# A change to a kernel

A Trainium2 kernel in raw Bass. Each change is traced through the code before it is run; then its result is given, and at the end why.

## The inputs

From the reference program:

~~~python
D_MODEL = 1024
BATCH = 1
SEQ = 256
DEPTH = 2
DEC_BATCH = 1
DEC_SEQ = 32
PAST_LEN = 512
CHUNK = 64
HEAD_DIM = 64
A_HEADS = 4
IDX_HEADS = 8
IDX_DIM = 32
TOPK_MAX = 256
B_GROUPS = 4
B_CHUNK = 128
C_HEADS = 4
D_HEADS = 4
BRANCH_WIDTH = 4 * HEAD_DIM
N_BRANCH = 4
D_FF = 2816
CONV_W = 3
Q_BLOCK = 128
ROPE_THETA = 10000.0
EPS = 1e-6
F_BIAS_INIT = 2.0
IN_SIZES = (A_HEADS * HEAD_DIM, A_HEADS * HEAD_DIM, A_HEADS * HEAD_DIM,
            IDX_HEADS * IDX_DIM, IDX_DIM, IDX_HEADS,
            B_GROUPS * HEAD_DIM, B_GROUPS * HEAD_DIM,
            C_HEADS * HEAD_DIM, C_HEADS * HEAD_DIM, C_HEADS * HEAD_DIM, C_HEADS,
            D_HEADS * HEAD_DIM, D_HEADS * HEAD_DIM, D_HEADS * HEAD_DIM)
IN_COLS = sum(IN_SIZES)
kernel_name = 'hybrid_streaming_encoder_step'
~~~

The reference program's inputs, by name, type and shape:

~~~text
x_prompt: float32 [1, 256, 1024]
x_sample: float32 [1, 32, 1024]
cache_a_k: float32 [2, 1, 512, 4, 64]
cache_a_v: float32 [2, 1, 512, 4, 64]
cache_a_kidx: float32 [2, 1, 512, 32]
cache_c_k: float32 [2, 1, 512, 4, 64]
cache_c_v: float32 [2, 1, 512, 4, 64]
cache_c_logf: float32 [2, 1, 512, 4]
cache_d_k: float32 [2, 1, 512, 4, 64]
cache_d_v: float32 [2, 1, 512, 4, 64]
state_ffn_conv: float32 [2, 1, 2, 5632]
c_prompt: float32 [1, 1024]
c_sample: float32 [1, 1024]
norm1_g: float32 [2, 1024]
norm2_g: float32 [2, 1024]
w_mod: float32 [2, 1024, 6144]
b_mod: float32 [2, 6144]
w_in: float32 [2, 1024, 3116]
f_bias: float32 [2, 4]
lnv_g: float32 [2, 256]
lnv_b: float32 [2, 256]
w_spatial: float32 [2, 4, 128, 128]
b_spatial: float32 [2, 4, 128]
w_branch: float32 [2, 4, 256, 1024]
w_gate: float32 [2, 1024, 4096]
b_gate: float32 [2, 4096]
w_out: float32 [2, 1024, 1024]
w_up: float32 [2, 1024, 5632]
w_conv: float32 [2, 3, 5632]
b_conv: float32 [2, 5632]
w_down: float32 [2, 2816, 1024]
final_g: float32 [1024]
~~~

## The kernel

This version passes the check below. Parts that the changes do not touch are left out, as marked.

~~~python
from contextlib import ExitStack
import concourse.bass as bass
from concourse import mybir
F32 = mybir.dt.float32
F32R = mybir.dt.float32r
ALU = mybir.AluOpType
ACT = mybir.ActivationFunctionType
X = mybir.AxisListType.X
P = 128
DM = 1024
DEPTH = 2
TP, TS = 256, 32
T = TP + TS
PAST = 512
# ... lines 15 to 19 left out
KT = DM // P
# ... lines 21 to 36 left out
PIECE = 1024
NMOD = 48
# ... lines 39 to 41 left out
MOD_BLOCKS = NMOD // 4
Q_IN, Q_GATE, Q_BRANCH, Q_OUT, Q_UP = 0, 26, 58, 66, 74
# ... lines 44 to 65 left out
OUT_TILE = TURN0[-1]
DOWN_TILE = OUT_TILE + KT
# ... lines 68 to 80 left out
def parts_of(q):
    if not NIN <= q < Q_OUT:
        return [(("piece", q), 0, KT, 0)]
    parts = []
# ... lines 85 to 99 left out
AHEAD = 3
NI, NU = 6, 4
C_ID, C_ONE = 0, P
# ... lines 103 to 112 left out
NCONST = C_HALF + 2
# ... lines 114 to 123 left out
CC = T + 2
GAP = 2 + TP
UPB, SILB, PRODB = 0, 4, 6
def encoder(nc, x_fm, mod_first, mod_vecs, c_fm, stream, vecs, consts, final_g, keys_t, vals, kidx_t, logf_past, w_sp_t,
            y_fm, o_proj, o_ki, o_vb, o_logf, o_conv):
    with ExitStack() as ctx:
        top = [0]
        def place(name, shape, dt, at=None):
# ... lines 132 to 145 left out
        cst, _, _ = place("cst", [P, NCONST], F32)
        vec, _, _ = place("vec", [P, NVEC], F32)
        x, _, _ = place("x", [P, KT, T], F32)
        work, work_at, _ = place("work", [P, KT, T], F32)
        hh, _, _ = place("hh", [P, KT, CC], F32R)
        hl, _, _ = place("hl", [P, KT, CC], F32R)
        oh, _, _ = place("oh", [P, KT, CC], F32R)
# ... lines 153 to 169 left out
        at = [gates_at]
# ... lines 171 to 200 left out
        mod, _, _ = place("mod", [P, NMOD, 2], F32)
        mvec, _, _ = place("mvec", [P, DEPTH * NMV], F32)
        norm_a, _, _ = place("norm_a", [P, 2, KT, 2], F32)
        d_new, _, _ = place("d_new", [TS, 2, P], F32, at=kix_at)
        tail, _, _ = place("tail", [P, 2 * FT, 2, 2], F32)
        fg, _, _ = place("fg", [P, KT], F32)
        rstd, _, _ = place("rstd", [P, T], F32)
        shifts, _, _ = place("shifts", [P, NI, 2], F32)
        ctx.enter_context(nc.sbuf_tensor("fence", [P, top[0] - base + 64], mybir.dt.uint8))
        ps = ctx.enter_context(nc.psum_tensor("ps", [P, 8, 512], F32))
# ... lines 211 to 214 left out
        def signal(name, n):
            per_layer[name] = n
            return sem(name)
        raw_loaded = [sem(f"raw_loaded{s}") for s in range(RING)]
        bank_free = [sem(f"bank_free{b}") for b in range(2)]
        TILES2 = (DOWN_TILE + KT) // 2
# ... lines 221 to 240 left out
        squared = signal("squared", 2 * KT)
        squares_added = signal("squares_added", 2 * KT)
        sums_ready = signal("sums_ready", 2)
        rstd_guess = signal("rstd_guess", 2)
        x_scaled = signal("x_scaled", 2 * KT)
# ... lines 246 to 252 stand in the diff
        up_scaled = signal("up_scaled", NU)
        up_shifted = signal("up_shifted", NU)
        swapped = signal("swapped", 7)
# ... lines 256 to 319 left out
        y_ready = sem("y_ready")
# ... lines 321 to 326 left out
        def upto(l, signal, k=None):
            n = per_layer[signal.name]
            return l * n + ((n if k is None else k) + start_at.get(signal.name, 0))
        def taken(l, tiles):
            return l * TILES2 + (tiles + 1)
# ... lines 332 to 356 left out
        def _(sp):
# ... lines 358 to 364 left out
            sp.dma_start(cst[:, 0:EARLY_CONST], consts[:, 0:EARLY_CONST]).then_inc(start_loaded, 16)
            sp.dma_start(mvec[:], mod_vecs[:, 0:DEPTH * NMV]).then_inc(start_loaded, 16)
            load_first(8, MOD_A)
            for l in range(DEPTH):
# ... lines 369 to 387 left out
                if l == 0:
                    sp.dma_start(cst[:, EARLY_CONST:], consts[:, EARLY_CONST:]).then_inc(consts_loaded, 16)
                    sp.dma_start(fg[:], final_g).then_inc(consts_loaded, 16)
                sp.wait_ge(bank_free[0], taken(l, 0))
                sp.wait_ge(bank_free[1], taken(l, 0))
# ... lines 393 to 437 left out
                        t = stores[q - first_store]
                        sp.dma_start(o_proj[l, q - first_store], proj[:, t:t + 2, :]).then_inc(proj_stored, 16)
                split_rounds(Q_OUT // 2, NSPLIT // 2, NMOD)
# ... lines 441 to 447 stand in the diff
            sp.wait_ge(tail_stored, DEPTH * 16 + 1)
        @block.gpsimd
        def _(pool):
            for s in (*bank_free, lo_ready, piece_done, tail_stored):
                pool.sem_inc(s, 1)
            for l in range(DEPTH):
# ... lines 454 to 465 left out
                def norm_low(n, a=0, b=KT):
                    high, dst, src, w = (hh, hl, work, T) if n == 1 else (oh, ol, hup, CC)
                    for k in range(a, b):
                        pool.wait_ge(hh_ready, upto(l, hh_ready, (n - 1) * KT + k + 1))
                        nc.gpsimd.tensor_tensor(dst[:, k, 0:w], src[:, k, :], high[:, k, 0:w].bitcast(F32),
                                                ALU.subtract).then_inc(hl_ready, 1)
                def lows_and_norm(q, n, steps):
                    for pieces, a, b in steps:
                        lows(q, q + pieces)
                        q += pieces
                        norm_low(n, a, b)
                        pool.sem_inc(settled, 1)
                    return q
                if l == 0:
                    pool.wait_ge(hl_ready, upto(l, hl_ready, KT))
                    q = Q_IN + 2
# ... lines 482 to 488 stand in the diff
            mm = nc.tensor.matmul
            ident = cst[:, C_ID:C_ID + P]
            def turn(out, in_):
                k = in_.shape[0]
                return mm(out, in_, ident[0:k, 0:k], start=True, stop=True, is_transpose=True)
            def mod_quad(bank, j, half, pieces):
                for g in range(4):
                    at = 32 * (4 * half + g)
                    i = mm(ps[32 * g:32 * g + 32, bank, :], cpad[:, at + 30 - 2 * j:at + 62 - 2 * j],
# ... lines 498 to 500 left out
            def mod_turn(bank, blocks, taken_rows):
                pe.wait_ge(rows_taken, taken_rows)
                for m in range(4):
                    i = mm(ps[:, bank, m * 32:m * 32 + 2 * blocks], mod_rows[:, m * P:(m + 1) * P],
                           sel[:, 0:2 * blocks], start=True, stop=True, skip_group_check=True)
                i.then_inc(rows_turned, 1)
            def sum_squares(l, n):
                pe.wait_ge(squares_added, upto(l, squares_added, (n - 1) * KT))
                mm(ps[:, 7, 0:T], cst[:, C_ONE:C_ONE + P], work[:, 0, :], start=True, stop=True).then_inc(sums_ready, 1)
            pe.wait_ge(c_sig, 1)
            for n in range(MOD_A_PAIRS):
                if n == 5:
                    pe.wait_ge(start_loaded, 16 * 2)
                    sum_squares(0, 1)
# ... lines 515 to 517 left out
            for l in range(DEPTH):
# ... lines 519 to 525 left out
                def product(out, slot, wcols, terms, ready=None, before=0):
                    n = len(terms)
                    for i, (k, high, low) in enumerate(terms):
# ... lines 529 to 533 left out
                        last = mm(out, wlo[:, slot, a:b], high, start=False, stop=(i == n - 1 and wcols[3]))
# ... lines 535 to 544 left out
                def mixer_tile(n, out, terms, ready=None):
                    for i, (high, low) in enumerate(terms):
# ... lines 547 to 554 left out
                        last = mm(out, wlo[:, slot, w], high, start=False, stop=(i == len(terms) - 1))
                    last.then_inc(piece_done, 1)
                pe.wait_ge(mod_ready, upto(l, mod_ready, 0))
                pe.sem_inc(settled, 1)
                def swap(n):
# ... lines 560 to 562 left out
                    pe.wait_ge(bank_free[t % 2], taken(l, t // 2 + 1))
# ... lines 564 to 570 left out
                    mm(ps[:, SWAP_BANK[n], 0:T], cst[:, perm:perm + P], proj[:, t, :], start=True, stop=True).then_inc(swapped, 1)
# ... lines 572 to 769 left out
                def branch_tile(q):
# ... lines 771 to 774 left out
                    if j < 0:
                        pe.wait_ge(bank_free[TURN0[q] % 2], taken(l, TURN0[q] // 2))
# ... lines 777 to 784 left out
                for q, tile in enumerate(TILES):
# ... lines 786 to 792 left out
                    if l == 0 and t == 0:
                        pe.wait_ge(lo_ready, upto(l, lo_ready, 2))
                        for b in range(2):
                            pe.wait_ge(bank_free[b], taken(l, 0))
# ... lines 797 to 803 left out
                    if l and t < NI:
                        pe.wait_ge(lo_ready, upto(l, lo_ready, q + 1))
                        pe.wait_ge(bank_free[t % 2], taken(l, t // 2))
# ... lines 807 to 812 left out
                    else:
                        pe.wait_ge(bank_free[TURN0[q] % 2], taken(l, TURN0[q] // 2))
# ... lines 815 to 820 left out
                    if t == 6:
                        pe.wait_ge(bank_free[MISC % 2], taken(l, MISC // 2 + 1))
# ... lines 823 to 829 left out
                    if t == 8:
                        pe.wait_ge(w_read, upto(l, w_read))
                        mm(ps[:, 7, 32:32 + IH], cst[0:TS, C_REP:C_REP + P], small[0:TS, 32:40], start=True, stop=True).then_inc(w_spread, 1)
# ... lines 833 to 846 left out
                    if t == 20:
                        pe.wait_ge(kv_d_loaded, upto(l, kv_d_loaded))
                        pe.wait_ge(scored, upto(l, scored))
                        pe.wait_ge(bank_free[0], taken(l, NIN // 2 - 5))
                        pe.wait_ge(bank_free[1], taken(l, NIN // 2 - 5))
# ... lines 852 to 893 left out
                for m in range(KT):
                    t = OUT_TILE + m
                    pe.wait_ge(lo_ready, upto(l, lo_ready, Q_OUT + m + 1))
                    pe.wait_ge(bank_free[t % 2], taken(l, t // 2))
                    product(ps[:, t % 2, 0:T], slot_for(l, Q_OUT + m), (1, 0, True, True), merged_terms,
                            merged_l if m == 0 else None).then_inc(piece_done, 1)
                def up_piece(slot, q, bank, convolved_tiles, ready=None):
                    pe.wait_ge(lo_ready, upto(l, lo_ready, q + 1))
                    if convolved_tiles is not None:
                        pe.wait_ge(convolved, upto(l, convolved, convolved_tiles))
                    product(ps[:, bank, 2:2 + CC], slot, (1, 0, True, True), up_terms, ready, KT).then_inc(piece_done, 1)
                for j in range(NU):
                    pe.wait_ge(lo_ready, upto(l, lo_ready, Q_UP + j + 1))
                    o = ps[:, up_bank(j), 2:2 + CC]
                    if j == 0:
                        pe.wait_ge(pads_ready, upto(l, pads_ready, 1))
                        i = first_tile(o, slot_for(l, Q_UP), 2)
                    else:
                        i = product(o, slot_for(l, Q_UP + j), (1, 0, True, True), u_terms[2])
                    i.then_inc(piece_done, 1)
                pe.wait_ge(pads_ready, upto(l, pads_ready, 2))
                for j in range(4):
                    up_piece(slot_for(l, Q_UP + j), Q_UP + 4 + j, UPB + j, j + 1 if j >= 2 else None, hl_ready if j == 0 else None)
                with pe.Fori(0, 2 * FT // 4 - 2) as r:
                    for j in range(4):
                        up_piece(slot_for(l, Q_UP + j), r * 4 + (Q_UP + 8 + j), UPB + j, r * 4 + (j + 5))
                pe.wait_ge(convolved, upto(l, convolved, 2 * FT - 2))
                pe.sem_inc(settled, 1)
                for m in range(KT):
                    k0 = 0
                    t = DOWN_TILE + m
                    pe.wait_ge(bank_free[t % 2], taken(l, t // 2))
                    for c in range(3):
                        n = 3 * m + c
                        pe.wait_ge(lo_ready, upto(l, lo_ready, Q_DOWN + n + 1))
                        if m == 0:
                            pe.wait_ge(fal_ready, upto(l, fal_ready, k0 + DOWN_SPLIT[c]))
# ... lines 931 to 937 stand in the diff
            eps = cst[:, C_EPS:C_EPS + 1]
            def exp_and_log():
                nc.scalar.preload_act_table_set("natural_log_exp_and_others")
            exp_and_log()
            act.wait_ge(c_loaded, 16)
            A(cmod[:, :, 2:4], cmod[:, :, 0:2], ACT.Exp, scale=-1.0).then_inc(c_exp, 1)
            act.wait_ge(x_loaded, 16)
            for k in range(KT):
                A(work[:, k, :] if k else ps[:, 7, 0:T], x[:, k, :], ACT.Square).then_inc(squared, 1)
            act.wait_ge(start_loaded, 16 * 2)
            count = [0]
            for l in range(DEPTH):
                def in_order(ins, at=0):
                    count[0] += 1
                    ins.then_inc(act_own, 1)
                    act.wait_ge(act_own, count[0] + at)
                def high(q):
                    slot = slot_for(l, q)
                    act.wait_ge(raw_loaded[slot], loaded(l, q))
                    if l or q >= RING:
                        act.wait_ge(piece_done, upto(l, piece_done, done(q - RING)))
                    else:
                        act.wait_ge(piece_done, upto(l, piece_done, 0))
                    A(whi[:, slot, :], raw[:, slot, :], ACT.Copy).then_inc(hi_ready, 1)
                def high_in_loop(r, q, k, step):
# ... lines 963 to 965 left out
                    A(whi[:, slot, :], raw[:, slot, :], ACT.Copy).then_inc(hi_ready, 1)
                def split_pieces(a, b):
                    for q in range(a, b):
                        if q + AHEAD < NSPLIT + (AHEAD if l + 1 < DEPTH else 0):
                            high(q + AHEAD)
# ... lines 971 to 992 stand in the diff
                    A(rstd[:], rstd[:], ACT.Exp, scale=-0.5).then_inc(rstd_guess, 1)
                def norm_high(n, a, b):
                    h, src, w = (hh, work, T) if n == 1 else (oh, hup, CC)
                    for k in range(a, b):
                        act.wait_ge(h_scaled, upto(l, h_scaled, (n - 1) * KT + k + 1))
                        A(h[:, k, 0:w], src[:, k, :], ACT.Copy).then_inc(hh_ready, 1)
                def take_scaled(t):
                    act.wait_ge(in_scaled, upto(l - 1, in_scaled, t + 1))
                    for g, (a, b, c) in enumerate(((0, TP, 0), (TP, T, TP + 2))):
                        i = A(proj[:, t, a:b], ps[:, t % 2, c:c + b - a], ACT.Identity, scale=cst[:, C_QS + t:C_QS + t + 1],
                              bias=shifts[:, t, g:g + 1])
                    i.then_inc(bank_free[t % 2], 1)
                if l == 0:
                    root(1)
                    for q in range(AHEAD):
                        high(q)
                    norm_high(1, 0, KT)
                else:
                    high(AHEAD)
                    root(1)
                    high(AHEAD + 1)
                    for t in range(NI):
                        take_scaled(t)
                        if t + 2 < NI:
                            high(AHEAD + t + 2)
                        norm_high(1, *IN_CHUNKS[t])
                def take_proj(t, bank):
                    act.wait_ge(piece_done, upto(l, piece_done, t + 1))
                    A(proj[:, t, :], ps[:, bank, 0:T], ACT.Copy, scale=cst[:, C_QS + t:C_QS + t + 1]).then_inc(bank_free[bank], 1)
                def take_gate(q, b, m):
# ... lines 1023 to 1026 left out
                    elif g >= GB:
                        n = TURN0[branch_no(g - GB)]
                        act.wait_ge(bank_free[n % 2], taken(l, n // 2 + 1))
                    v = V_GATE + KT * BRANCHES[b] + m
                    A(gb[:, g % GB, :], ps[:, t % 2, 0:T], ACT.Sigmoid if g in DIRECT else ACT.Identity,
                      bias=vec[:, v:v + 1]).then_inc(bank_free[t % 2], 1)
                def sigmoid(a, b):
                    for g in (b - 2, b - 1):
                        n = TURN0[gate_no(g)]
                        act.wait_ge(bank_free[n % 2], taken(l, n // 2 + 1))
# ... lines 1037 to 1040 left out
                def rows_out(sample_bank, taken_out):
                    A(vt[:, 0:2, :], ps[:, 4, :].rearrange("p (c n) -> p c n", c=2), ACT.Copy)
                    A(vt[0:TS, 2, :], ps[0:TS, sample_bank, 0:256], ACT.Copy).then_inc(taken_out, 1)
# ... lines 1044 to 1062 left out
                def take_out(j, t):
                    A(oh[:, t, 0:T], ps[:, 6 + j, 0:T], ACT.Copy).then_inc(oh_ready, 1)
# ... lines 1065 to 1114 left out
                def merged_high(m):
                    act.wait_ge(merged, upto(l, merged, m + 1))
                    A(oh[:, MERGED_AT[m], 0:T], ps[:, branch_bank(branch_no(KT * (NB - 1) + m)), 0:T], ACT.Copy).then_inc(merged_h, 1)
                for q, tile in enumerate(TILES):
# ... lines 1119 to 1133 left out
                    if t == 8:
                        act.wait_ge(bank_free[0], taken(l, (BV + 2) // 2))
                        act.wait_ge(bank_free[1], taken(l, (BV + 2) // 2))
                        A(proj[:, BU:BU + 4, :], proj[:, BU:BU + 4, :], ACT.Gelu_apprx_tanh).then_inc(gelued, 1)
                        exp_and_log()
                    if t == 12:
                        act.wait_ge(centred, upto(l, centred))
                        A(scr[:], proj[:, BV:BV + 2, :], ACT.Square).then_inc(centred_squared, 1)
                    if t == 13:
                        act.wait_ge(var_ready, upto(l, var_ready))
                        in_order(A(rstd[:], ps[:, 7, 0:T], ACT.Ln, scale=1.0 / 256, bias=eps))
                        A(rstd[:], rstd[:], ACT.Exp, scale=-0.5).then_inc(b_guess, 1)
# ... lines 1146 to 1181 left out
                    if t in (34, 44):
                        exp_and_log()
# ... lines 1184 to 1189 left out
                    if t == 33:
                        act.wait_ge(f_ready, upto(l, f_ready))
                    if tile[0] == "in":
                        if l == 0 or t >= NI:
# ... lines 1194 to 1208 stand in the diff
                    act.wait_ge(up_scaled, upto(l, up_scaled, j + 1))
                    for g, (a, n) in enumerate(((2, TP), (4 + TP, TS))):
                        o = ps[:, up_bank(j), a:a + n]
                        i = A(o, o, ACT.Identity, bias=shifts[:, j, g:g + 1])
# ... lines 1213 to 1220 stand in the diff
                    if r is None and p == 0:
                        shift_up(3)
                    if r is not None or p >= 1:
                        silu(p - 1, 1 - odd)
                    up_tile(p, odd, 1, r)
                    if r is not None or p >= 1:
# ... lines 1227 to 1237 stand in the diff
                        (lambda base: slice(p + base, p + base + 1))
                    if g == 1 and (r is not None or p >= 2):
                        act.wait_ge(product_ready, upto(l, product_ready, p - 1))
                    act.wait_ge(state_in, upto(l, state_in, p * 2 + (g + 1)))
                    bank = up_bank(u) if r is None and p == 0 else UPB + u
                    A(conv[:, u, :], ps[:, bank, 2:2 + CC], ACT.Identity, scale=vec[:, at(V_CONV + 2 * 2 * FT + g * FT)],
                      bias=vec[:, at(V_CB + g * FT)])
                    ends = ps[:, bank:bank + 1, TP:TP + 68].rearrange("p o (s c) -> p o s c", s=2)[:, :, :, 0:2]
                    A(tail[:, at(g * FT)], ends, ACT.Copy).then_inc(tap_ready, 1)
# ... lines 1247 to 1251 left out
                def product_high(p, odd):
                    act.wait_ge(product_ready, upto(l, product_ready, p + 1))
                    A(fah[:, bass.ds(p, 1), :] if not isinstance(p, int) else fah[:, p:p + 1, :],
                            ps[:, PRODB + odd:PRODB + odd + 1, 0:CC], ACT.Copy).then_inc(fah_ready, 1)
# ... lines 1256 to 1263 left out
                silu(FT - 1, 1)
                product_high(FT - 1, 1)
                exp_and_log()
                act.wait_ge(fal_ready, upto(l, fal_ready))
# ... lines 1268 to 1277 stand in the diff
                        square_down(m - 1)
                    split_pieces(Q_DOWN + 3 * m + 2, Q_DOWN + 3 * m + 3)
                square_down(KT - 1)
            act.wait_ge(sums_ready, upto(DEPTH, sums_ready, 1))
            A(rstd[:], ps[:, 7, 0:T], ACT.Ln, scale=1.0 / DM, bias=eps).then_inc(fin[2], 1)
            act.wait_ge(fin[2], 1)
            A(rstd[:], rstd[:], ACT.Exp, scale=-0.5).then_inc(fin[3], 1)
        @block.vector
        def _(dve):
# ... lines 1287 to 1290 left out
            V.tensor_scalar(cs, cs, 1.0, None, ALU.add).then_inc(c_ready, 1)
# ... lines 1292 to 1294 left out
            V.tensor_tensor(cpad[:].rearrange("p (k n) -> p k n", n=32)[:, 0:KT, 30:32], cs, cmod[:, :, 0:2], ALU.mult).then_inc(c_sig, 1)
            def newton(link, n):
                y, v = rstd[:], ps[:, 7, 0:T]
                link(V.scalar_tensor_tensor(v, v, n * EPS, y, ALU.add, ALU.mult))
                link(V.scalar_tensor_tensor(v, v, -0.5 / n, y, ALU.mult, ALU.mult))
                link(V.scalar_tensor_tensor(y, v, 1.5, y, ALU.add, ALU.mult))
            def add_square(l, n, k):
                at = (n - 2) * KT + k + 1
                dve.wait_ge(squared, upto(l, squared, at))
                if k == 0:
# ... lines 1305 to 1311 stand in the diff
                V.tensor_copy(mod_rows[:], ps[:, bank, :]).then_inc(rows_taken, 1)
            def mod_add(bank, turned_rows, m0, blocks, at):
                dve.wait_ge(rows_turned, turned_rows)
                for m in range(4):
                    tiles = slice(m0 + m, m0 + 4 * blocks, 4)
                    i = V.tensor_tensor(mod[:, tiles, :],
                                        ps[:, bank, m * 32:m * 32 + 2 * blocks].rearrange("p (j g) -> p j g", g=2),
                                        mvec[:, at + m:at + 4 * blocks:4].unsqueeze(2).broadcast_to([P, blocks, 2]), ALU.add)
                i.then_inc(mod_ready, 1)
            def norm_scale(link, n, scale_at, g_at):
                link(V.tensor_scalar(norm_a[:, n], mod[:, scale_at:scale_at + KT, :], 1.0, None, ALU.add))
                link(V.tensor_tensor(norm_a[:, n], norm_a[:, n], mvec[:, g_at].unsqueeze(2).broadcast_to([P, KT, 2]), ALU.mult))
            dve.wait_ge(start_loaded, 16 * 2)
            quarter = lambda g: cst[:, C_ID + 32 * g:C_ID + 32 * g + 32]
            V.tensor_tensor(sel[:], quarter(0), quarter(1), ALU.add).then_inc(c_ready, 1)
            for g in (2, 3):
                dve.wait_ge(c_ready, g + 2)
                V.tensor_tensor(sel[:], sel[:], quarter(g), ALU.add).then_inc(c_ready, 1)
            V.tensor_reduce(quarters[:], cst[:, C_ID:C_ID + P].rearrange("p (g n) -> p g n", g=4), X, ALU.add).then_inc(c_ready, 1)
# ... lines 1331 to 1340 left out
            for k in range(KT):
                V.tensor_tensor(work[:, k, :], x[:, k, :], rstd[:], ALU.mult).then_inc(x_scaled, 1)
# ... lines 1343 to 1350 left out
            for l in range(DEPTH):
                def in_order(ins, at=0):
                    count[0] += 1
                    ins.then_inc(dve_own, 1)
                    dve.wait_ge(dve_own, count[0] + at)
                def affine(n, k, scaled):
                    for g, (a, b) in enumerate(((0, TP), (TP, T))):
                        o = work[:, k, a:b] if n == 1 else hup[:, k, a + 2 * g:b + 2 * g]
                        i = V.tensor_scalar(o, scaled[:, a:b], norm_a[:, n - 1, k, g:g + 1],
                                            mod[:, 24 * (n - 1) + k, g:g + 1], ALU.mult, ALU.add)
                    i.then_inc(h_scaled, 1)
                def normed(n, a, b):
                    half = [ps[:, bank, 2:2 + T] for bank in (6, 2 if n == 1 else 1)]
                    at = (n - 1) * KT
                    for k in range(a, b + 1):
                        if k < b:
                            if k > 1:
                                dve.wait_ge(h_scaled, upto(l, h_scaled, at + k - 1))
                            V.tensor_tensor(half[k % 2], x[:, k, :], ps[:, 7, 0:T], ALU.mult).then_inc(x_scaled, 1)
# ... lines 1370 to 1372 left out
                def scale_tile(t, bank, at, scale):
                    dve.wait_ge(piece_done, upto(l, piece_done, done(t)))
                    j = t if t < Q_OUT else t - Q_UP
                    gap = ps[:, bank, at + TP:at + TP + 2]
                    if scale is None:
                        V.tensor_copy(shifts[:, j, :], gap)
                    else:
                        V.tensor_scalar(shifts[:, j, :], gap, scale, None, ALU.mult)
                    for a, b, c in ((0, TP, at), (TP, T, at + TP + 2)):
# ... lines 1382 to 1393 stand in the diff
                        add_square(l + 1, 1, m)
                    dve.wait_ge(uh_ready, upto(l, uh_ready, (2 - n) * KT + m + 1))
                    uh, ul = (oh, ol) if n == 1 else (hh, hl)
# ... lines 1397 to 1409 stand in the diff
                if l == 0:
                    for k in range(KT):
                        dve.wait_ge(x_scaled, upto(l, x_scaled, k + 1))
                        affine(1, k, work[:, k, :])
# ... lines 1414 to 1417 left out
                else:
                    dve.wait_ge(rstd_guess, upto(l, rstd_guess, 1))
                    newton(in_order, DM)
                    for t in range(NI):
                        scale_tile(t, t % 2, 0, cst[:, C_QS + t:C_QS + t + 1])
                        if t == 0:
                            in_order(V.tensor_copy(ps[:, 7, 0:T], rstd[:]))
                        normed(1, *IN_CHUNKS[t])
                def rotate(n):
# ... lines 1427 to 1429 left out
                    V.tensor_tensor(ps[:, b, 0:T], ps[:, b, 0:T], cst[:, sin:sin + T], ALU.mult)
                    in_order(V.tensor_tensor(scr[:, n % 2, :], proj[:, t, :], cst[:, cos:cos + T], ALU.mult))
                    V.tensor_tensor(proj[:, t, :], ps[:, b, 0:T], scr[:, n % 2, :], ALU.add).then_inc(roped, 1)
                parts = ((0, P, P), (P, 2 * P, P), (3 * P, PAST + TS, TS))
                def add_score(n):
                    c, h = n // IH, n % IH
                    a, nk, m = parts[c]
# ... lines 1437 to 1440 left out
                    if h == 0:
                        V.tensor_scalar(s, d, w, None, ALU.mult).then_inc(scored, 1)
                    else:
                        dve.wait_ge(scored, upto(l, scored, n))
                        V.scalar_tensor_tensor(s, d, w, s, ALU.mult, ALU.add).then_inc(scored, 1)
                def choose(c, rounds, last=False):
# ... lines 1447 to 1454 left out
                    if last:
                        V.tensor_scalar(s, s, 0.5 * (TAKEN + INADMISSIBLE), MASKED, ALU.is_gt, ALU.mult).then_inc(chosen, 1)
                def take_low(j, t, k):
                    dve.wait_ge(oh_ready, upto(l, oh_ready, k + 1))
                    V.tensor_tensor(ol[:, t, 0:T], ps[:, 6 + j, 0:T], oh[:, t, 0:T].bitcast(F32), ALU.subtract).then_inc(ol_ready, 1)
                strict = cst[:, C_STRICT:C_STRICT + P]
                keep_new = d_new[:, 0, :].rearrange("p (b n) -> p b n", b=2)
                def mask_z(h):
                    z = ps[:, 2 + h % 2, :].rearrange("p (a n) -> p a n", n=P)[:, 0:3:2, :]
                    dve.wait_ge(z_ready, upto(l, z_ready, h + 1))
                    V.tensor_tensor(z, z, strict.unsqueeze(1).broadcast_to([P, 2, P]), ALU.add).then_inc(z_masked, 1)
                def keep(h):
                    b = h % 2
                    dve.wait_ge(z_log, upto(l, z_log, h + 1))
                    V.scalar_tensor_tensor(d_keep[:, b, :], ps[:, 2 + b, :], 0.0, d_keep[:, b, :], ALU.max, ALU.add).then_inc(keep_ready, 1)
# ... lines 1470 to 1523 left out
                def merged_low(m):
# ... lines 1525 to 1527 left out
                    V.tensor_tensor(ol[:, c, 0:T], y, oh[:, c, 0:T].bitcast(F32), ALU.subtract).then_inc(merged_l, 1)
                def weigh(b, m):
# ... lines 1530 to 1533 left out
                    if g in DIRECT:
                        gate = TURN0[gate_no(g)]
                        dve.wait_ge(bank_free[gate % 2], taken(l, gate // 2 + 1))
                    else:
                        dve.wait_ge(sigmoided, upto(l, sigmoided, (1, 3, 4)[b]))
                    if b == 0:
                        V.tensor_tensor(sums_m[:, m, :], y, gb[:, g % GB, :], ALU.mult).then_inc(bank_free[TURN0[n] % 2], 1)
                    else:
                        V.tensor_tensor(y, y, gb[:, g % GB, :], ALU.mult).then_inc(weighted, 1)
                def add_up(b, m):
# ... lines 1544 to 1548 left out
                    else:
                        dve.wait_ge(bank_free[TURN0[before] % 2], taken(l, TURN0[before] // 2 + 1))
                    if b == NB - 1:
                        V.tensor_tensor(y, y, sums_m[:, m, :], ALU.add).then_inc(merged, 1)
                    elif late(TILES[n]) >= 0:
                        V.tensor_tensor(sums_m[:, m, :], y, sums_m[:, m, :], ALU.add).then_inc(late_added, 1)
                    else:
                        V.tensor_tensor(sums_m[:, m, :], y, sums_m[:, m, :], ALU.add).then_inc(bank_free[TURN0[n] % 2], 1)
# ... lines 1557 to 1568 left out
                for tile in TILES:
# ... lines 1570 to 1588 left out
                    if t == 7:
                        rotate(2)
                        V.tensor_tensor(wsp[:], wsp[:], cst[:, C_SPAT:C_SPAT + P].unsqueeze(1).broadcast_to([P, 4, P]), ALU.mult).then_inc(spatial_masked, 1)
# ... lines 1592 to 1647 left out
                    if t == 19:
                        dve.wait_ge(spatial_ready, upto(l, spatial_ready))
                        for j in range(2):
# ... lines 1651 to 1654 left out
                            V.tensor_tensor(ps[:, 6 + j, 0:T], ps[:, 6 + j, 0:T], proj[:, BU + j, :], ALU.mult).then_inc(b_gated, 1)
# ... lines 1656 to 1661 left out
                    if t == 22:
                        dve.wait_ge(znew_ready, upto(l, znew_ready))
                        z4 = znew.rearrange("p b (j n) -> p b j n", j=2)
                        V.tensor_tensor(z4, z4, strict[0:TS, 0:TS].unsqueeze(1).unsqueeze(1).broadcast_to([TS, 2, 2, TS]), ALU.add).then_inc(znew_masked, 1)
                        mask_z(1)
                        keep(0)
                    if t == 23:
                        dve.wait_ge(znew_log, upto(l, znew_log))
                        V.scalar_tensor_tensor(keep_new, znew, 0.0, keep_new, ALU.max, ALU.add).then_inc(znew_keep, 1)
# ... lines 1671 to 1696 left out
                    if t == 54:
                        dve.wait_ge(mod_ready, upto(l, mod_ready, 1))
                        norm_scale(in_order, 1, 4 * KT, slice(l * NMV + M_G2, l * NMV + M_G2 + KT))
# ... lines 1700 to 1705 left out
                    if l + 1 < DEPTH:
                        if t == mod_step(MOD_PAIRS - 1) + 1:
                            mod_take(MOD_BANK, upto(l, mod_read, MOD_PAIRS))
                        if t == mod_step(MOD_PAIRS - 1) + 2:
                            mod_add(MOD_BANK, upto(l, rows_turned, 2), 0, MOD_A_PAIRS // 2, (l + 1) * NMV)
                dve.wait_ge(merged_l, upto(l, merged_l))
                V.memset(hup[:, :, TP:TP + 2], 0.0)
# ... lines 1713 to 1719 stand in the diff
                dve.wait_ge(rstd_guess, upto(l, rstd_guess, 2))
                newton(in_order, DM)
                for j in range(3):
                    scale_tile(Q_UP + j, up_bank(j), 2, None)
                    if j == 0:
                        in_order(V.tensor_copy(ps[:, 7, 0:T], rstd[:]))
                    normed(2, *UP_CHUNKS[j])
                def convolve(p, odd, g):
# ... lines 1728 to 1736 left out
                    else:
                        dve.wait_ge(piece_done, upto(l, piece_done, p * 2 + (done(Q_UP) + g)))
                    V.tensor_copy(up[:, GAP:GAP + 2], vec[:, state]).then_inc(state_in, 1)
                    dve.wait_ge(tap_ready, upto(l, tap_ready, p * 2 + (g + 1)))
                    conv_link(V.scalar_tensor_tensor(conv[:, u, :], up[:, 1:1 + CC], w[1], conv[:, u, :], ALU.mult, ALU.add))
                    V.scalar_tensor_tensor(conv[:, u, :], up[:, 0:CC], w[0], conv[:, u, :], ALU.mult, ALU.add).then_inc(convolved, 1)
                def multiply(p, odd):
                    dve.wait_ge(silued, upto(l, silued, p + 1))
                    dve.wait_ge(convolved, upto(l, convolved, p * 2 + 2))
                    V.tensor_tensor(ps[:, PRODB + odd, 0:CC], ps[:, SILB + odd, 0:CC], conv[:, 2 * odd + 1, :], ALU.mult).then_inc(product_ready, 1)
# ... lines 1747 to 1750 left out
                def conv_link(ins):
                    in_order(ins, conv_at[0])
# ... lines 1753 to 1761 left out
                scale_tile(Q_UP + 3, up_bank(3), 2, None)
# ... lines 1763 to 1772 left out
                multiply(FT - 1, 1)
                product_low(FT - 1, 1)
                if l + 1 < DEPTH:
                    dve.wait_ge(mod_ready, upto(l, mod_ready, 2))
# ... lines 1777 to 1789 stand in the diff
            def link(ins):
                count[0] += 1
# ... lines 1792 to 1799 stand in the diff
def _constants(np):
    c = np.zeros((P, NCONST), np.float32)
    i, j = np.arange(P)[:, None], np.arange(P)[None, :]
    c[:, C_ID:C_ID + P] = i == j
    for at, width in ((C_PA, HD), (C_PI, IDX)):
# ... lines 1805 to 1814 left out
    c[:, C_ONE:C_ONE + P] = 1
# ... lines 1816 to 1834 left out
def _layout(np, a):
# ... lines 1836 to 1841 left out
    mod = np.stack([w.reshape(4, 2, P, MOD_BLOCKS, 512).transpose(3, 0, 2, 1, 4).reshape(NMOD, P, PIECE)
# ... lines 1843 to 1852 left out
    at = np.concatenate([[0], np.cumsum(widths)])
# ... lines 1854 to 1917 left out
~~~

## The check

Each version is built for the chip and then run in the instruction-level simulator with its race detector on. The run must end, and the outputs must be finite and agree with the reference within bounds. A version can fail by a data race, a semaphore race, a deadlock, NaN or inf, wrong values, a read of memory that it has not written, or a refusal by the build. The simulator fills memory that was never written with NaN and refuses most reads of bytes that still belong to an earlier tile.

## Change 1, to the kernel above

~~~diff
--- before.py
+++ after.py
@@ -246,7 +246,6 @@
         h_scaled = signal("h_scaled", 2 * KT)
         hh_ready = signal("hh_ready", 2 * KT)
         hl_ready = signal("hl_ready", 2 * KT)
-        residual = signal("residual", 2 * KT)
         uh_ready = signal("uh_ready", 2 * KT)
         ul_ready = signal("ul_ready", 2 * KT)
         in_scaled = signal("in_scaled", NI)
@@ -441,7 +440,7 @@
                 sp.wait_ge(tap_ready, upto(l, tap_ready))
                 sp.dma_start(o_conv[l], tail[:].rearrange("p t s c -> p t (s c)")).then_inc(tail_stored, 16)
             for k in range(0, KT, 2):
-                sp.wait_ge(y_ready, k + 2)
+                sp.wait_ge(y_ready, k // 2 + 1)
                 sp.dma_start(y_fm[:, k:k + 2, :], work[:, k:k + 2, :]).then_inc(y_stored, 16)
             sp.wait_ge(y_stored, 16 * KT // 2)
             sp.wait_ge(proj_stored, DEPTH * 16 * N_PROJ_STORES)
@@ -482,7 +481,7 @@
                 else:
                     q = lows_and_norm(Q_IN + AHEAD, 1, ((3, 0, 1), (1, 1, 4), (1, 4, KT)))
                 lows(q, Q_UP + AHEAD)
-                q = lows_and_norm(Q_UP + AHEAD, 2, ((1, 0, 2), (1, 2, 5), (1, 5, KT)))
+                q = lows_and_norm(Q_UP + AHEAD, 2, ((2, 0, 3), (1, 3, KT)))
                 lows(q, NSPLIT + (AHEAD if l + 1 < DEPTH else 0))
         @block.tensor
         def _(pe):
@@ -931,7 +930,10 @@
                         terms = [(k, fah[:, k0 + k, :], fal[:, k0 + k, :]) for k in range(DOWN_SPLIT[c])]
                         product(ps[:, t % 2, 0:CC], slot_for(l, Q_DOWN + n), (1, 0, c == 0, c == 2), terms).then_inc(piece_done, 1)
                         k0 += DOWN_SPLIT[c]
-            sum_squares(DEPTH, 1)
+            pe.wait_ge(squares_added, upto(DEPTH, squares_added, -1))
+            mm(ps[:, 7, 0:T], cst[:, C_ONE:C_ONE + P], work[:, 0, :], start=True, stop=False)
+            pe.wait_ge(squared, upto(DEPTH, squared, 0))
+            mm(ps[:, 7, 0:T], cst[:, C_ONE:C_ONE + P], work[:, KT - 1, :], start=False, stop=True).then_inc(sums_ready, 1)
         @block.scalar
         def _(act):
             A = nc.scalar.activation
@@ -971,22 +973,14 @@
                 def u_shift(n):
                     u = oh if n == 1 else hh
                     A(u[:, :, TP:TP + 2], mod[:, 24 * (n - 1):24 * (n - 1) + KT, :], ACT.Copy)
-                def square(n, m, bank, cols):
-                    at = (2 - n) * KT + m + 1
-                    act.wait_ge(residual, upto(l, residual, at))
-                    o = work[:, m, :] if m else ps[:, 7, 0:T]
-                    if cols[1] == TP:
-                        A(o, ps[:, bank, 0:T], ACT.Square).then_inc(squared, 1)
-                    else:
-                        A(o[:, 0:TP], ps[:, bank, 0:TP], ACT.Square)
-                        A(o[:, TP:T], ps[:, bank, cols[1]:cols[1] + TS], ACT.Square).then_inc(squared, 1)
-                    for g, ((a, b), c, o) in enumerate(zip(((0, TP), (TP, T)), cols, (0, TP + 2))):
-                        u = oh if n == 1 else hh
-                        i = A(u[:, m, o:o + b - a], ps[:, bank, c:c + b - a], ACT.Copy, scale=norm_a[:, n - 1, m, g:g + 1])
-                    i.then_inc(uh_ready, 1)
-                def last_square(m, tile):
+                def square(m, tile):
                     act.wait_ge(bank_free[tile % 2], taken(l, tile // 2 + 1))
                     A(work[:, m, :] if m else ps[:, 7, 0:T], x[:, m, :], ACT.Square).then_inc(squared, 1)
+                def u_high(n, m):
+                    u = oh if n == 1 else hh
+                    for g, (a, b, o) in enumerate(((0, TP, 0), (TP, T, TP + 2))):
+                        i = A(u[:, m, o:o + b - a], x[:, m, a:b], ACT.Copy, scale=norm_a[:, n - 1, m, g:g + 1])
+                    i.then_inc(uh_ready, 1)
                 def root(n):
                     act.wait_ge(sums_ready, upto(l, sums_ready, n))
                     in_order(A(rstd[:], ps[:, 7, 0:T], ACT.Ln, scale=1.0 / DM, bias=eps))
@@ -1194,15 +1188,15 @@
                             take_proj(t, t % 2)
                     else:
                         take_gate(q, *tile[1:])
-                exp_and_log()
                 act.wait_ge(merged_l, upto(l, merged_l))
+                high(Q_OUT + AHEAD)
                 u_shift(2)
                 for m in range(KT):
-                    high(Q_OUT + m + AHEAD)
-                    if m:
-                        square(2, m - 1, (m - 1) % 2, (0, TP))
-                square(2, KT - 1, (KT - 1) % 2, (0, TP))
-                high(Q_UP + AHEAD)
+                    square(m, OUT_TILE + m)
+                    u_high(2, m)
+                    high(Q_OUT + m + 1 + AHEAD)
+                    if m == 3:
+                        exp_and_log()
                 root(2)
                 nc.scalar.preload_act_table_set("silu_and_others")
                 def shift_up(j):
@@ -1213,8 +1207,7 @@
                     i.then_inc(up_shifted, 1)
                 for j in range(3):
                     shift_up(j)
-                    if j < 2:
-                        high(Q_UP + AHEAD + 1 + j)
+                    high(Q_UP + AHEAD + 1 + j)
                     norm_high(2, *UP_CHUNKS[j])
                 def up_pair(p, odd, r=None):
                     up_tile(p, odd, 0, r)
@@ -1227,11 +1220,7 @@
                         product_high(p - 1, 1 - odd)
                 def up_tile(p, odd, g, r):
                     u = 2 * odd + g
-                    if r is None:
-                        q = Q_UP + 2 * p + g + AHEAD
-                        if q >= Q_UP + AHEAD + 3:
-                            high(q)
-                    else:
+                    if r is not None:
                         q = Q_UP + 2 * odd + 4 + g + AHEAD
                         high_in_loop(r, q, done(q - RING), RING)
                     at = (lambda base: bass.ds(p + base, 1)) if not isinstance(p, int) else \
@@ -1268,10 +1257,11 @@
                 if l + 1 < DEPTH:
                     u_shift(1)
                 def square_down(m):
+                    square(m, DOWN_TILE + m)
                     if l + 1 < DEPTH:
-                        square(1, m, m % 2, (0, TP + 2))
+                        u_high(1, m)
                     else:
-                        last_square(m, DOWN_TILE + m)
+                        in_order(A(x[:, m, :], x[:, m, :], ACT.Copy, scale=fg[:, m:m + 1]))
                 for m in range(KT):
                     split_pieces(Q_DOWN + 3 * m, Q_DOWN + 3 * m + 2)
                     if m:
@@ -1305,7 +1295,8 @@
                     dve.sem_inc(squares_added, 1)
                     return
                 dve.wait_ge(squares_added, upto(l, squares_added, at - 1))
-                V.tensor_tensor(work[:, 0, :] if k == KT - 1 else ps[:, 7, 0:T], ps[:, 7, 0:T], work[:, k, :],
+                last = KT - 1 if l < DEPTH else KT - 2
+                V.tensor_tensor(work[:, 0, :] if k == last else ps[:, 7, 0:T], ps[:, 7, 0:T], work[:, k, :],
                                 ALU.add).then_inc(squares_added, 1)
             def mod_take(bank, pairs_read):
                 dve.wait_ge(mod_read, pairs_read)
@@ -1382,12 +1373,16 @@
                         o = ps[:, bank, c:c + b - a]
                         i = V.tensor_tensor(o, o, rstd[:, a:b], ALU.mult)
                     i.then_inc(in_scaled if t < Q_OUT else up_scaled, 1)
-                def add_back(n, m, bank, gate_at, cols):
-                    parts = list(enumerate(zip(((0, TP), (TP, T)), cols, (0, TP + 2))))
-                    for g, ((a, b), c, o) in parts:
-                        y = ps[:, bank, c:c + b - a]
-                        i = V.scalar_tensor_tensor(y, y, mod[:, gate_at + m, g:g + 1], x[:, m, a:b], ALU.mult, ALU.add)
-                    i.then_inc(residual, 1)
+                def add_back(m, tile, gate_at, cols):
+                    for g, ((a, b), c) in enumerate(zip(((0, TP), (TP, T)), cols)):
+                        i = V.scalar_tensor_tensor(x[:, m, a:b], ps[:, tile % 2, c:c + b - a], mod[:, gate_at + m, g:g + 1],
+                                                   x[:, m, a:b], ALU.mult, ALU.add)
+                    i.then_inc(bank_free[tile % 2], 1)
+                def u_low(n, m, tile):
+                    dve.wait_ge(bank_free[tile % 2], taken(l, tile // 2 + 1))
+                    if m:
+                        dve.wait_ge(ul_ready, upto(l, ul_ready, (2 - n) * KT + m))
+                    in_order(V.tensor_copy(ps[:, 6, 0:T], x[:, m, :]))
                     if n == 2:
                         add_square(l, 2, m)
                     else:
@@ -1397,13 +1392,10 @@
                     if m == 0:
                         V.tensor_tensor(ul[:, :, TP:TP + 2], mod[:, 24 * (n - 1):24 * (n - 1) + KT, :],
                                         uh[:, :, TP:TP + 2].bitcast(F32), ALU.subtract)
-                    for g, ((a, b), c, o) in parts:
-                        i = V.scalar_tensor_tensor(ul[:, m, o:o + b - a], ps[:, bank, c:c + b - a], norm_a[:, n - 1, m, g:g + 1],
+                    for g, (a, b, o) in enumerate(((0, TP, 0), (TP, T, TP + 2))):
+                        i = V.scalar_tensor_tensor(ul[:, m, o:o + b - a], ps[:, 6, a:b], norm_a[:, n - 1, m, g:g + 1],
                                                    uh[:, m, o:o + b - a].bitcast(F32), ALU.mult, ALU.subtract)
                     i.then_inc(ul_ready, 1)
-                    for g, ((a, b), c, o) in parts:
-                        i = V.tensor_copy(x[:, m, a:b], ps[:, bank, c:c + b - a])
-                    i.then_inc(bank_free[bank], 1)
                 def first_low(k):
                     dve.wait_ge(hh_ready, upto(l, hh_ready, k + 1))
                     V.tensor_tensor(hl[:, k, 0:T], work[:, k, :], hh[:, k, 0:T].bitcast(F32), ALU.subtract).then_inc(hl_ready, 1)
@@ -1713,7 +1705,8 @@
                 V.memset(ps[:, 2:6, 0:2], 0.0).then_inc(pads_ready, 1)
                 for m in range(KT):
                     dve.wait_ge(piece_done, upto(l, piece_done, done(Q_OUT + m)))
-                    add_back(2, m, m % 2, 16, (0, TP))
+                    add_back(m, OUT_TILE + m, 16, (0, TP))
+                    u_low(2, m, OUT_TILE + m)
                 for b in range(2):
                     dve.wait_ge(bank_free[b], taken(l, DOWN_TILE // 2))
                 V.memset(ps[:, 0:2, 0:2], 0.0).then_inc(pads_ready, 1)
@@ -1777,13 +1770,10 @@
                     norm_scale(in_order, 0, KT, slice((l + 1) * NMV + M_G1, (l + 1) * NMV + M_G1 + KT))
                 for m in range(KT):
                     dve.wait_ge(piece_done, upto(l, piece_done, done(Q_DOWN + 3 * m + 2)))
+                    add_back(m, DOWN_TILE + m, 40, (0, TP + 2))
                     if l + 1 < DEPTH:
-                        add_back(1, m, m % 2, 40, (0, TP + 2))
-                    else:
-                        for g, ((a, b), c) in enumerate(zip(((0, TP), (TP, T)), (0, TP + 2))):
-                            i = V.scalar_tensor_tensor(x[:, m, a:b], ps[:, m % 2, c:c + b - a], mod[:, 40 + m, g:g + 1],
-                                                       x[:, m, a:b], ALU.mult, ALU.add)
-                        i.then_inc(bank_free[m % 2], 1)
+                        u_low(1, m, DOWN_TILE + m)
+                    elif m < KT - 1:
                         add_square(l + 1, 1, m)
             dve.wait_ge(fin[3], 1)
             count = [0]
@@ -1792,8 +1782,9 @@
                 ins.then_inc(fin[4], 1)
                 dve.wait_ge(fin[4], count[0])
             newton(link, DM)
-            for k in range(KT):
-                V.scalar_tensor_tensor(work[:, k, :], x[:, k, :], fg[:, k:k + 1], rstd[:], ALU.mult, ALU.mult).then_inc(y_ready, 1)
+            for k in range(0, KT, 2):
+                V.tensor_tensor(work[:, k:k + 2, :], x[:, k:k + 2, :], rstd[:].unsqueeze(1).broadcast_to([P, 2, T]),
+                                ALU.mult).then_inc(y_ready, 1)
 CONV_LINKS = 4
 _OUTS = [("y_fm", (P, KT, T)), ("o_proj", (DEPTH, 6, P, 2, T)), ("o_ki", (DEPTH, IDX, T)), ("o_vb", (DEPTH, 2, P, TS)),
          ("o_logf", (DEPTH, NH, T)), ("o_conv", (DEPTH, P, 2 * FT, 4))]
~~~

### Trace

1. The hunks, in order.
 - Signal `residual` is removed.
 - SP waits `y_ready` for `k // 2 + 1`.
 - Pool's norm-2 steps become `((2, 0, 3), (1, 3, KT))`, so `settled` gets one increment fewer per layer.
 - PE ends with two matmuls into bank 7, from `work[:, 0]` and `work[:, 7]`.
 - ACT: `square` reads x behind `bank_free`, and `u_high` reads x.
 - ACT: the out loop issues `high` in a new order, and `exp_and_log` moves to m == 3.
 - ACT: `high(Q_UP + 6)` moves from `up_tile` to j == 2.
 - ACT: in the last layer x is scaled by `fg` in place.
 - DVE: `add_square` ends at KT-2 for the final sum.
 - DVE: `add_back` writes x, and `u_low` stages x in bank 6.
 - DVE: the final output is four pair products.

2. `residual`: do printed lines still use it? The old `square` and `add_back` were its printed users and both are rewritten. ACT now waits `bank_free[tile % 2]` at `taken(l, tile // 2 + 1)`. The old code used bank m % 2 where PE used t % 2, so OUT_TILE is even, and so is DOWN_TILE = OUT_TILE + 8. For m = 0, 3, 7 the banks are 0, 1, 1, and the waits rise by 0, 1, 3 above `taken(l, OUT_TILE // 2 + 1)`. `add_back` increments once per tile, the count of the old copy back to x. PE's waits and the DVE's `taken(l, DOWN_TILE // 2)` keep their meaning.

3. Is x ordered? `add_back` writes x[m] in two column groups, and the second carries the increment. ACT waits before `square` and `u_high`. DVE waits on the same value before `in_order(V.tensor_copy(ps[:, 6, 0:T], x[:, m, :]))`. That matters because the Trainium skill's VectorE page says its DRAIN does not make a same-engine read after write safe. The next write of x[m], a phase later, follows the DVE's `uh_ready` wait, which follows both ACT reads.

4. Is bank 6 free for `u_low`? In the out phase DVE has waited for all of `merged_l`, and PE writes banks 0 and 1, then the up banks; the pads cover banks 2 to 5. In the down phase bank 6 was PRODB. The pieces of the first down tile waited `fal_ready`, the last of them for all of it, so `product_high` and `product_low` had finished reading it. For m = 1..7 the copy waits `ul_ready` at m (n = 2) or 8 + m (n = 1), the previous reader's increment. `in_order` covers the read of bank 6. Left-out lines may use bank 6 for modulation; nothing printed does so in these phases.

5. Bank 7 and the sums. Squares at m = 0 go to bank 7 by ACT; the DVE waits `squared` before adding. The initial eight squares imply a start offset of 8, since `add_square(0, 1, 0)` asks for upto(0, -7) = 1. The total of `squared` is 8 + 2·16 = 40, and `upto(DEPTH, squared, 0)` is 32 + 0 + 8 = 40, after the m = 7 square. For `squares_added`, dropping the last addition leaves 39, and `upto(DEPTH, squares_added, -1)` is 39. At l = DEPTH, `last` is 6, so the partial sum of 0..6 lands in `work[:, 0]`; PE adds `work[:, 7]` by `start=False`. Bank 7 has no DVE reader of the running sum left once 39 is reached. The sum is complete, with one `sums_ready` increment.

6. ACT's order in the out phase: can it deadlock? RING is 4 from the loop step (four pieces per trip). `high(Q_OUT + AHEAD)` comes first; after m = 0, 3, 7 come Q_OUT+4, +7, +11 = Q_UP+3. Each asks for piece Q_OUT+m, which is already done once `bank_free` for m has arrived. PE's next pieces have their high parts three ahead. DVE's chain is add_back, copy, `squared`, `uh_ready`; ACT supplies these in that order with no wait back on `ul_ready`. No cycle.

7. The moved table load: before m == 3 ACT runs Copy and Square under the earlier set. The skill's ScalarE page lists copy among fillers of every set; Square is not named in its filler examples, though the compiler places needed loads. `root(2)`, which uses Ln and Exp, comes after the preload.

8. The up phase. j = 0, 1, 2 now issue Q_UP+4, +5, +6, asking for pieces Q_UP, +1, +2; `shift_up(j)` waited for `up_scaled` j + 1, which follows that piece. Pool does lows Q_UP+3 and +4, then `norm_low` 0..2, whose highs come by ACT's first chunks without need of Q_UP+5 lows. Then it does lows +5 and k = 3..7, and q returns Q_UP+6 as before. PE's first four up pieces need lows only to Q_UP+3. No cycle. `settled` is incremented by PE and Pool alike, and no printed line waits on it.

9. Does removing the `r is None` branch lose pieces? Old p = 0, 1 issued only Q_UP+6. Loop trips start at Q_UP+7, and ten trips of four reach Q_UP+46 = Q_DOWN+2, exactly where `split_pieces` starts at Q_DOWN+3. The loop bounds are left out; this fits FT = 22 as 2 + 20 pairs. If pairs after the loop ran with r None, four pieces would be missing; the printed lines do not settle that.

10. The last layer. `square` reads x[m], then ACT writes x[m] scaled by `fg`. Is the write after read on one engine ordered? The skill's ScalarE queue is strict FIFO, and the warning in step 3 concerns reading after writing, but neither says that the detector accepts an overwrite with no wait between. `in_order` waits for completion before the final `fin[2]`, and DVE waits `fin[3]`, so its x reads see scaled values. `fg` came by DMA under `consts_loaded`, which the DVE had to be behind for its old read and for cos/sin; ACT is behind DVE by many waits. The DVE no longer reads old x in that span.

11. The output: `work[:, k:k+2] = x * rstd` with `rstd` broadcast to [P, 2, T] is legal for SBUF operands and equals x·fg·rstd. PE's reads of `work` precede `sums_ready`. `y_ready` reaches 1..4, matching SP's waits 1, 2, 3, 4. `add_back` and `u_low` give one PSUM input each.

12. Nothing printed fails. The riskiest new access is the in-place x scaling after `square`; the left-out up loop is the other residue. The forecast is a pass.

Verdict before the run: it passes the check (chance of passing: 73 in 100).

### Result

The version passed the check.

## Why change 1 passed

A near version deadlocked:

~~~text
DeadlockException: Deadlock detected!
simulate(): machine quiescent with 22 timeline(s) still parked — deadlock:
  core 0 I-12212: parked on SemWait { wait: SyncWait { sync_type: semaphore, id: 218, ant_name: Some("final3"), wait_mode: sem_ge_imm, wait_value: Some(1), wait_reg: None }, receive_overhead_ns: 7 }
  core 0 I-12236: parked on SemWait { wait: SyncWait { sync_type: semaphore, id: 96, ant_name: Some("barrier_Pool_Activation_PE_DVE_SP_gather"), wait_mode: sem_ge_imm, wait_value: Some(4), wait_reg: None }, receive_overhead_ns: 8 }
[cut]
~~~

From that version to this one:

~~~diff
--- before.py
+++ after.py
@@ -931,5 +931,5 @@
                         product(ps[:, t % 2, 0:CC], slot_for(l, Q_DOWN + n), (1, 0, c == 0, c == 2), terms).then_inc(piece_done, 1)
                         k0 += DOWN_SPLIT[c]
-            pe.wait_ge(squares_added, upto(DEPTH, squares_added, KT - 1))
+            pe.wait_ge(squares_added, upto(DEPTH, squares_added, -1))
             mm(ps[:, 7, 0:T], cst[:, C_ONE:C_ONE + P], work[:, 0, :], start=True, stop=False)
             pe.wait_ge(squared, upto(DEPTH, squared, 0))
~~~

The place most easily broken is the final sum, which now skips one addition: `elif m < KT - 1` stops at m = 6, and PE itself adds `work[:, KT - 1, :]`. So the count PE waits for had to change. The deciding rule comes from the code: a wait must not exceed the increments that the program makes.

`squares_added` gets 8 increments before the layers, 16 in layer 0, and 8 + 7 in layer 1: 39. The start offset and the additions before the layers stand in left-out lines, but `add_square(0, 1, 0)` asks for `upto(0, squared, -7)` and the first sum waits for `upto(0, squares_added, 0)`, so 8 fits both. Then `upto(DEPTH, squares_added, -1)` is 32 - 1 + 8 = 39, and the DVE's last write, `work[:, 0, :]` at k = 6, is behind it. `upto(DEPTH, squared, 0)` is 40, the square at m = 7, so both operands are written before PE reads them.

The near version asked for KT - 1, that is 32 + 7 + 8 = 47, eight more than ever come. PE never makes the last `sums_ready` increment, ACT never reaches `fin[3]`, and the DVE stays in `dve.wait_ge(fin[3], 1)`. The message's wait on "final3" for 1 is likely that one, and the barrier wait for 4 likely an engine behind it. The single differing line explains both.

On a chip. No chip run of this version is shown, and a pass in the simulator leaves that open.

The trace in hindsight. The forecast was right. Step 5 decided it: it counted 39 increments of `squares_added` and 40 of `squared` against the two PE waits, which is the count that the near version got wrong. Steps 4, 8, 9 and 10 rested partly on left-out lines: other users of bank 6, `UP_CHUNKS` and whether anything waits on `settled`, the bounds of the up loop, and where `consts_loaded` is waited for. The pass settles step 9's doubt about missing pieces and shows that one `settled` increment fewer per layer is harmless in the simulator.

To carry over. When a change drops the last addition of a running sum and lets another engine finish it, recount every increment of that semaphore over all layers, start offset included, and compare the total with the wait.
